# A change to a kernel

A Trainium2 kernel in raw Bass. Each change is traced through the code before it is run; then its result is given, and at the end why.

## The inputs

From the reference program:

~~~python
D_MODEL = 1024
BATCH = 1
SEQ = 1024
DEPTH = 1
D_MIX = D_MODEL
N_BRANCH = 3
LRU_HEADS = 4
LRU_BLOCK = D_MIX // LRU_HEADS
LRU_CONV_WIDTH = 4
LRU_C = 8.0
HGRN_HEADS = 8
HGRN_DK = D_MIX // HGRN_HEADS
HGRN_DV = D_MIX // HGRN_HEADS
HGRN_CHUNK = 64
GATE_CLIP = 30.0
CONF_WIDTH = 31
MEM_LEN = 256
XA_HEADS = 4
XA_HEAD_DIM = D_MODEL // XA_HEADS
D_FF = 4 * D_MODEL
EPS = 1e-6
IN_SPLIT_SIZES = (D_MIX, D_MIX,
                  D_MIX, D_MIX, D_MIX, D_MIX,
                  D_MIX, D_MIX,
                  N_BRANCH * D_MODEL)
N_IN = sum(IN_SPLIT_SIZES)
kernel_name = "hybrid_rglru_hgrn2_conformer_block"
~~~

The reference program's inputs, by name, type and shape:

~~~text
x: float32 [1, 1024, 1024]
mem: float32 [1, 256, 1024]
hgrn_lower_bounds: float32 [1, 1024]
norm_pre_mix: float32 [1, 1024]
norm_post_mix: float32 [1, 1024]
w_in: float32 [1, 1024, 11264]
lru_conv_w: float32 [1, 4, 1024]
lru_conv_b: float32 [1, 1024]
lru_wx: float32 [1, 4, 256, 256]
lru_bx: float32 [1, 1024]
lru_wa: float32 [1, 4, 256, 256]
lru_ba: float32 [1, 1024]
lru_lambda: float32 [1, 1024]
hgrn_norm_g: float32 [1, 128]
conf_dw_w: float32 [1, 31, 1024]
conf_dw_b: float32 [1, 1024]
conf_ln_g: float32 [1, 1024]
conf_ln_b: float32 [1, 1024]
w_branch: float32 [1, 3, 1024, 1024]
w_mix_out: float32 [1, 1024, 1024]
norm_pre_xa: float32 [1, 1024]
norm_post_xa: float32 [1, 1024]
mem_norm_g: float32 [1, 1024]
xa_wq: float32 [1, 1024, 1024]
xa_wkv: float32 [1, 1024, 2048]
xa_wo: float32 [1, 1024, 1024]
norm_pre_mlp: float32 [1, 1024]
norm_post_mlp: float32 [1, 1024]
mlp_w1: float32 [1, 1024, 4096]
mlp_w2: float32 [1, 4096, 1024]
~~~

## The kernel

This version passes the check below. Parts that the changes do not touch are left out, as marked.

~~~python
from contextlib import ExitStack
import concourse.bass as bass
from concourse import mybir
F32 = mybir.dt.float32
F32R = mybir.dt.float32r
U8 = mybir.dt.uint8
ACT = mybir.ActivationFunctionType
ALU = mybir.AluOpType
AX_X = mybir.AxisListType.X
P = 128
D = 1024
T = 1024
M = 256
KB = D // P
HALF = T // 2
QUARTER = HALF // 2
KEPT = KB // 2
CHUNK = 128
NCH = T // CHUNK
LEVELS = 7
TIME_ORDER = (0, 1, 2, 3, 7, 6, 5, 4)
CW, LW = 31, 4
FFB = 4
EPS = 1e-6
# ... lines 25 to 28 left out
XA_SCALE = float(D // XA_HEADS) ** -0.5
MT = M // P
ST = HALF // P
(G_PRE_MIX, G_POST_MIX, G_PRE_XA, G_POST_XA, G_PRE_MLP, G_POST_MLP, G_MEM, HLB, LRU_B, LRU_BX,
# ... lines 33 to 35 left out
NP = CONF_W + CW
# ... lines 37 to 60 left out
class Steps:
    def __init__(self, eng, sem):
        self.eng, self.sem, self.base, self.k = eng, sem, 0, 0
    def at(self, ins):
        ins.then_inc(self.sem, 1)
        self.k += 1
        return self.base + self.k
    def wait(self, value):
        self.eng.wait_ge(self.sem, value)
    def loop(self, per, start=0):
        self.per, self.start, self.before = per, start, self.base + self.k
# ... lines 72 to 82 left out
def build(nc, xT, memT, wall, lru_gates, params, masks, ident_in, out):
    with ExitStack() as ctx:
        def sem(name):
            return ctx.enter_context(nc.semaphore(name))
        def sems(name, n=2):
            return [sem(f"{name}{i}") for i in range(n)]
        origin = -(-nc.sbuf_base // 64) * 64
        def at(name, offset, shape, dt=F32):
            return nc.alloc_sbuf_tensor_at(name, shape, dt, offset=origin + offset)
        ROW = T * 4
        HROW = HALF * 4
        ident = at("ident", 0, [P, P])
        ones = at("ones", 512, [P, P], F32R)
        par = at("par", 1472, [P, KB, NP])
# ... lines 97 to 105 left out
        HT = WGT + 6 * ROW
# ... lines 107 to 109 left out
        CONV = HT + 16 * ROW
# ... lines 111 to 119 left out
        ARENA = CONV + 2 * UB + 7 * ROW
        kv_sb = [at(f"kv{i}", CONV + 2 * i * ROW, s, F32R) for i, s in
                 enumerate(([P, KB, M], [P, KB, M], [P, MT, D], [P, MT, D]))]
# ... lines 123 to 128 left out
        xx = [at(f"xx{h}", CONV + h * 4 * ROW, [P, KB, HALF]) for h in range(2)]
# ... lines 130 to 179 left out
        xs_end = at("xs_end", HT, [P, 4, 2, HALF])
        xs_of = (xs_mix, xs_mix, xs_xa, xs_xa, xs_xa, xs_end)
        nacc = [at(f"nacc{h}", ARENA + 18 * ROW + h * HROW, [P, HALF]) for h in range(2)]
        rn = [at(f"rn{h}", ARENA + 19 * ROW + h * HROW, [P, HALF]) for h in range(2)]
# ... lines 184 to 187 left out
        vh, vl = (at(f"v_{s}", HT + (4 + 2 * i) * ROW, [P, MT, D], F32R) for i, s in enumerate(("hi", "lo")))
# ... lines 189 to 191 left out
        keep_hi, keep_lo = (at(f"keep_{s}", ARENA + i * KEPT * ROW, [P, KEPT, KB, P], F32R) for i, s in enumerate(("hi", "lo")))
        ps = [ctx.enter_context(nc.psum_tensor(f"ps{u}", [P, T], F32)) for u in range(2)]
        xa = ctx.enter_context(nc.psum_tensor("xa", [P, T], F32))
# ... lines 195 to 197 left out
        def key_bank(n):
            return ps[n % 2][:, n // 2 % 2 * HALF:n // 2 % 2 * HALF + M]
        def score_bank(st):
            return (xb[:, 0:M], xb[:, HALF:HALF + M], ps[0][:, 0:M], ps[1][:, 0:M])[st]
        def value_bank(i, dt):
            return ps[dt][:, HALF:] if i < 2 * XA_HEADS - 1 else xb[:, dt * HALF:(dt + 1) * HALF]
        stat = [xa[:, h * HALF:(h + 1) * HALF] for h in range(2)]
        def half_bank(u, r):
            return ps[u][:, r * HALF:(r + 1) * HALF]
# ... lines 207 to 214 left out
        x_d = dram("x_d", [D, T])
# ... lines 216 to 220 left out
        def quarter(q):
            return slice(q * QUARTER, (q + 1) * QUARTER)
        def end_pair(m0, q, t):
            return m0 + t // 2 + (2 * q if t >= KEPT else 0)
        def end_squares(q, t):
            return KB + t + 1 + (KEPT * q if t >= KEPT else 0)
        def end_sums(q, t):
            return KB - 2 + t + (3 * q if t >= KEPT else 0)
        def pc(c, j):
            return par[:, bass.ds(c, 1), j]
# ... lines 231 to 233 left out
        par_in, ident_loaded, mask_in, mem_in = sem("par_in"), sem("ident_loaded"), sem("mask_in"), sems("mem_in")
# ... lines 235 to 237 left out
        k_scaled = sem("k_scaled")
        w_split = sem("w_split")
        w_high = sem("w_high")
        mm_done = sem("mm_done")
        evac = sems("evac")
        dve_step, act_step = sem("dve_step"), sem("act_step")
        exps_ready = sem("exps_ready")
        consts_ready = sem("consts_ready")
        mem_sq_done, mem_acc_done, mem_stat, mem_rt = sem("mem_sq_done"), sem("mem_acc_done"), sem("mem_stat"), sem("mem_rt")
        mem_scaled, mem_normed = sem("mem_scaled"), sem("mem_normed")
        kv_hi_done, keys_stored, kv_stored, cmu_clear = sem("kv_hi_done"), sem("keys_stored"), sem("kv_stored"), sem("cmu_clear")
        xsq_done, xacc_done, x_stat, x_rt = sem("xsq_done"), sem("xacc_done"), sem("x_stat"), sem("x_rt")
        h_normed, h_hi_done, h_split = sem("h_normed"), sem("h_hi_done"), sem("h_split")
        conv_done, conv_stored, glu_stored, glu_loaded = sem("conv_done"), sem("conv_stored"), sem("glu_stored"), sems("glu_loaded")
        lg_loaded, lg_split, xc_ready, xc_hi_done, lru_split = (sem(s) for s in ("lg_loaded", "lg_split", "xc_ready", "xc_hi_done", "lru_split"))
        lmm_done, lgate_done, la_ready, ldec_done, lm_ready, lmult_done, ylru_ready = (
            sem(s) for s in ("lmm_done", "lgate_done", "la_ready", "ldec_done", "lm_ready", "lmult_done", "ylru_ready"))
        ylru_stored = sem("ylru_stored")
        hsig, hsigq, hsigg, diag_done, lv_ready, lv_done, lv_free = (
            sem(s) for s in ("hsig", "hsigq", "hsigg", "diag_done", "lv_ready", "lv_done", "lv_free"))
        vtr_done, vtok_done, kr_ready, ktr_done, krt_done, ds_done, state_ready = (
            sem(s) for s in ("vtr_done", "vtok_done", "kr_ready", "ktr_done", "krt_done", "ds_done", "state_ready"))
        out_done, osq_done, osq_hi_done, osq_split, oc_done, hstat_done, hrt_done, hy_ready, hy_stored, hy_free = (
            sem(s) for s in ("out_done", "osq_done", "osq_hi_done", "osq_split", "oc_done", "hstat_done", "hrt_done", "hy_ready", "hy_stored", "hy_free"))
        gate_stored = sems("gate_stored")
        csum_ready, cmean_mm, cdev_ready, cdev_sq, cvar_ready, cvar_mm, cstd_ready = (
            sem(s) for s in ("csum_ready", "cmean_mm", "cdev_ready", "cdev_sq",
                             "cvar_ready", "cvar_mm", "cstd_ready"))
        cdev_loaded, y_loaded = sems("cdev_loaded", KB // 2), sems("y_loaded")
        y_pre, y_hi_done, y_split = (sem(s) for s in ("y_pre", "y_hi_done", "y_split"))
        g_loaded = sems("g_loaded")
        mg_hi_done, mg_split = (sem(s) for s in ("mg_hi_done", "mg_split"))
        sq_done, sum_used, root_cols = sem("sq_done"), sem("sum_used"), sem("root_cols")
        nacc_ready, nstat_done, nrt_done = sems("nacc_ready"), sems("nstat_done"), sems("nrt_done")
        xs_loaded = sems("xs_loaded", 4)
        x_new, xnsq_done, xn_used, x_stored = (sem(s) for s in ("x_new", "xnsq_done", "xn_used", "x_stored"))
        hn_hi_done, hx_split = sem("hn_hi_done"), sem("hx_split")
        q_hi_done, k_loaded, v_loaded = sem("q_hi_done"), sem("k_loaded"), sem("v_loaded")
        sc_done, nmax_ready, exp_done, total_ready, p_ready, tr_done, pt_hi_done, pt_split, pv_done, o_hi_done, o_split = (
            sem(s) for s in ("sc_done", "nmax_ready", "exp_done", "total_ready", "p_ready", "tr_done", "pt_hi_done", "pt_split",
# ... lines 278 to 283 stand in the diff
        def turned(x, n):
            return x[:, 0:HALF] if n == 0 else x[:, HALF:T][:, ::-1]
        block = ctx.enter_context(nc.Block())
        @block.tensor
        def _(pe):
            def mm3(out, wh, wl, xh, xl, start, stop):
                nc.tensor.matmul(out, wh, xh, start=start, stop=False)
                nc.tensor.matmul(out, wh, xl, start=False, stop=False)
                return nc.tensor.matmul(out, wl, xh, start=False, stop=stop)
            def take(m, u):
                pe.wait_ge(w_split, 2 * (m - M0) + u + 1)
                pe.wait_ge(evac[u], m)
            def product(u, out, hi, lo, cols=slice(None)):
                for k in range(KB):
                    mm = mm3(out, w_hi[:, u, k], w_lo[:, u, k], hi[:, k, cols], lo[:, k, cols], k == 0, k == KB - 1)
                return mm
            def half_of(u, n):
                cols = slice(n * HALF, (n + 1) * HALF)
                return product(u, ps[u][:, cols], h_hi, h_lo, cols)
            def quarter_of(u, n, a):
                cols = slice(n * HALF, (n + 1) * HALF)
                for k in range(a * KB // 2, (a + 1) * KB // 2):
                    mm = mm3(ps[u][:, cols], w_hi[:, u, k], w_lo[:, u, k], h_hi[:, k, cols], h_lo[:, k, cols], k == 0, k == KB - 1)
# ... lines 307 to 332 left out
            def values_tile(n):
                slot, group, pair = KV_SLOT[n % 4], (n - KB) // 4, n % 4
                pe.wait_ge(kvw_loaded[slot], 16 * (n // 4 + 1))
                for mt in range(MT):
                    if n in (KB, KB + 4):
                        pe.wait_ge(evac[mt], KB // 2 - 1 + group)
                    for k in range(2):
                        mm = nc.tensor.matmul(ps[mt][:, group * HALF:(group + 1) * HALF],
# ... lines 341 to 357 left out
            for i in runs(pe, KB):
                m = N_CONF // 2 + i
                if first(i):
                    pe.wait_ge(w_split, 1)
                    pe.wait_ge(evac[0], KB // 2 + 2)
                    for k in range(KB):
                        pe.wait_ge(h_split, k + 1)
                        mm3(ps[0][:, 0:HALF], w_hi[:, 0, k], w_lo[:, 0, k], h_hi[:, k, 0:HALF], h_lo[:, k, 0:HALF], k == 0, k == KB - 1)
# ... lines 366 to 505 left out
            def post_stat(c):
                h, q = c % 2, 2 * (c // 2) + 1
                pe.wait_ge(nacc_ready[h], q)
                if c < 4:
                    nc.tensor.matmul(stat[h], ones[:].bitcast(F32), nacc[h][:], start=True, stop=True).then_inc(nstat_done[h], 1)
                    return
                squares_total(h, slice(0, HALF), KB)
            def squares_total(h, cols, squares):
                nc.tensor.matmul(stat[h][:, cols], ones[:].bitcast(F32), nacc[h][:, cols], start=True, stop=False)
                pe.wait_ge(ysq_done, squares)
                nc.tensor.matmul(stat[h][:, cols], ones[:].bitcast(F32), sqm[:, 1, cols], start=False, stop=True).then_inc(nstat_done[h], 1)
            def quarter_total(q):
                pe.wait_ge(nacc_ready[1], 5 + q)
                squares_total(1, quarter(q), end_squares(q, KB - 1))
            def last_block(n0):
                m0 = n0 // 2
                for j in range(KEPT // 2):
                    half_pair(m0 + j, j, hx_hi[1], hx_lo[1])
                for q in range(2):
                    cols = quarter(q)
                    for t in range(KEPT, KB):
# ... lines 527 to 530 left out
                        for k in range(KB):
                            mm = mm3(half_bank(u, m % 2)[:, 0:QUARTER], keep_hi[:, t - KEPT, k], keep_lo[:, t - KEPT, k],
                                     hx_hi[1][:, k, cols], hx_lo[1][:, k, cols], k == 0, k == KB - 1)
                        mm.then_inc(mm_done, 1)
                        if q and t == KEPT:
                            quarter_total(0)
                quarter_total(1)
            def pre_stat(c):
                h, q = c % 2, 2 * (c // 2) + 2
                pe.wait_ge(nacc_ready[h], q)
                nc.tensor.matmul(stat[h], ones[:].bitcast(F32), nacc[h][:], start=True, stop=True).then_inc(nstat_done[h], 1)
# ... lines 542 to 632 left out
        def _(dve):
            v = nc.vector
            s = Steps(dve, dve_step)
            def done(ins):
                s.wait(s.at(ins))
            def low(out, full, hi):
                return v.tensor_tensor(out, full, hi.bitcast(F32), ALU.subtract)
            def scaled(out, x, gain, r):
                return v.scalar_tensor_tensor(out, x, gain, r, ALU.mult, ALU.mult)
            def newton(y, t, total, scale):
                done(v.scalar_tensor_tensor(t, total, EPS / scale, t, ALU.add, ALU.mult))
                return v.scalar_tensor_tensor(y, t, 1.5, y, ALU.subtract, ALU.mult)
            def add(out, a, b):
                return v.tensor_tensor(out, a, b, ALU.add)
            def mul(out, a, b):
                return v.tensor_tensor(out, a, b, ALU.mult)
            def sub(out, a, b):
                return v.tensor_tensor(out, a, b, ALU.subtract)
            def affine(out, x, a, b):
                return v.tensor_scalar(out, x, a, b, ALU.mult, ALU.add)
# ... lines 653 to 656 left out
            v.memset(eps, EPS)
            def negated(gain):
                return v.tensor_scalar(der[:, NEG + NEG_GAINS.index(gain)], par[:, :, gain], -1.0, None, ALU.mult)
            dve.wait_ge(par_in, 16)
            done(negated(G_MEM))
            for i in range(2):
                dve.wait_ge(mem_in[i], 16)
                rows = slice(4 * i, 4 * i + 4)
                v.tensor_tensor(mem_g[:, rows], mem[:, rows],
                                der[:, NEG + NEG_GAINS.index(G_MEM), rows].rearrange("p (k o) -> p k o", o=1).to_broadcast([P, 4, M]),
                                ALU.mult).then_inc(mem_scaled, 1)
            dve.wait_ge(mem_sq_done, 2)
            v.tensor_reduce(m_acc[:], mem_sq[:].rearrange("p k m -> p m k"), AX_X, ALU.add).then_inc(mem_acc_done, 1)
            dve.wait_ge(mem_rt, 1)
            done(newton(m_r[:], m_acc[:], xa[:, 0:M], 1.0 / D))
            def token_scales():
# ... lines 673 to 675 left out
                v.tensor_reduce(m_rt[:], m_id[:], AX_X, ALU.add).then_inc(mem_normed, 1)
                for gain in NEG_GAINS[1:]:
                    done(negated(gain))
            def derived():
                LB, LB1, CA, TE, TW, TZ, TZ2, TP, TM, TR = (der[:, i] for i in range(10))
                sub(TM, par[:, :, HLB], par[:, :, HLB]).then_inc(consts_ready, 1)
# ... lines 682 to 684 left out
                done(sub(LB, TM, TM))
                affine(LB1, LB, -1.0, 1.0)
                done(v.tensor_scalar(TZ, TW, 2.0, None, ALU.add))
# ... lines 688 to 691 left out
                for c in (13, 11, 9, 7, 5, 3):
                    done(v.scalar_tensor_tensor(TP, TP, 1.0 / c, TZ2, ALU.add, ALU.mult))
                done(v.scalar_tensor_tensor(TP, TP, 1.0, TZ, ALU.add, ALU.mult))
                done(v.tensor_scalar(TM, par[:, :, LRU_LAM], -1.0, 0.0, ALU.mult, ALU.max))
                done(v.scalar_tensor_tensor(TM, TP, 2.0, TM, ALU.mult, ALU.add))
# ... lines 697 to 706 left out
            def square_sums(k):
# ... lines 708 to 710 left out
                else:
                    dve.wait_ge(xacc_done, k)
                    ins = add(x_acc[:], x_acc[:], xsq[:, k % 2])
# ... lines 714 to 722 left out
            def values_low(group, mt):
# ... lines 724 to 726 left out
                v.scalar_tensor_tensor(kv_sb[3][:, mt, cols], ps[mt][:, cols], m_rt[:, mt:mt + 1],
                                       kv_sb[2][:, mt, cols].bitcast(F32), ALU.mult, ALU.subtract).then_inc(evac[mt], 2)
            dve.wait_ge(x_rt, 1)
            done(newton(x_r[:], x_acc[:], xb[:], 1.0 / D))
            for j in range(KB // 2):
                for u in range(2):
                    t = 2 * j + u
                    scaled(ht[:, u], x_sb[:, t], neg_gain(G_PRE_MIX, t), x_r[:]).then_inc(h_normed, 1)
# ... lines 735 to 745 left out
            def conv_taps(src, c, taps, base):
                for j in taps:
                    w = pc(c, CONF_W + j)
                    acc = cacc[j % 2][:]
                    if j == CW - 1:
                        s.wait(base + j - 1)
                        ins = v.scalar_tensor_tensor(cout[:], src[:, j:j + T], w, acc, ALU.mult, ALU.add)
                    elif j >= 2:
                        s.wait(base + j - 1)
                        ins = v.scalar_tensor_tensor(acc, src[:, j:j + T], w, acc, ALU.mult, ALU.add)
# ... lines 756 to 764 left out
            def conv_end(q, stored, last, even=cout, odd=cacc[1]):
                s.wait(last)
                add(cout[:], even[:], odd[:]).then_inc(conv_done, 1)
# ... lines 768 to 770 left out
                add(cmu[:], cmu[:], cout[:]).then_inc(csum_ready, 1)
# ... lines 772 to 774 left out
            def glu(m, p):
                dve.wait_ge(evac[0], m + 1)
                dve.wait_ge(mm_done, 2 * m + 2)
                mul(ub[p][:, PAD:], ps[1][:], sigb[:]).then_inc(evac[1], 1)
            s.loop(CW)
            for i in runs(dve, KB // 2 - 1):
# ... lines 781 to 794 left out
                last = conv_taps(ub[0], 2 * i, range(16, CW), base)
                conv_end(i, not first(i), last)
# ... lines 797 to 807 left out
            for b in range(KB // 2):
                m = N_LRU // 2 + 2 * b
                for p in range(2):
# ... lines 811 to 813 left out
                    for j in range(1, LW):
                        ins = v.scalar_tensor_tensor(lxc[:, p], lxb[p][:, j:j + T], pc(c, LRU_W + j), lxc[:, p], ALU.mult, ALU.add)
# ... lines 816 to 829 left out
                for p in range(2):
                    dve.wait_ge(ldec_done, 2 * b + p + 1)
                    v.scalar_tensor_tensor(ltanh[:, p], lsq[:, p], 1.0, ltanh[:, p], ALU.add, ALU.mult).then_inc(lm_ready, 1)
                for p in range(2):
# ... lines 834 to 836 left out
                    s.wait(s.at(v.tensor_tensor_scan(lga[:, p], ldec[:, p], lgx[:, p], 0.0, ALU.mult, ALU.add)))
# ... lines 838 to 852 left out
            def queries(h, l, last):
                c = 2 ** (l - 1)
                s.wait(last)
# ... lines 856 to 873 left out
            def states(h):
# ... lines 875 to 877 left out
                for c in range(1, NCH - 1):
                    ch = slice(c * CHUNK, (c + 1) * CHUNK)
                    end = TIME_ORDER[c] * CHUNK + (CHUNK - 1 if c < NCH // 2 else 0)
                    ins = v.scalar_tensor_tensor(hg["state"][:, ch], hg["state"][:, (c - 1) * CHUNK:c * CHUNK],
                                                 f[:, end:end + 1], xa[:, ch], ALU.mult, ALU.add)
# ... lines 883 to 892 left out
            def normed_output(h, gated):
                dve.wait_ge(hrt_done, h)
                done(newton(hg["rt"][:], hg["nw"][:], xa[:], 1.0 / P))
                s.wait(gated)
                mul(gg[:], gg[:], hg["rt"][:]).then_inc(hy_ready, 1)
            def head(h):
# ... lines 899 to 902 left out
                for n in range(2):
                    ins = v.tensor_scalar(zc[:, n * HALF:(n + 1) * HALF], turned(ps[0], n), CLIP, -CLIP, ALU.min, ALU.max)
# ... lines 905 to 912 left out
                done(v.scalar_tensor_tensor(f[:], sn[:], lb, sp_[:], ALU.mult, ALU.add))
# ... lines 914 to 916 left out
                last = s.at(v.memset(right(b, 1), 1.0))
# ... lines 918 to 921 left out
                for n in range(2):
                    ins = v.scalar_tensor_tensor(q[:, n * HALF:(n + 1) * HALF], turned(ps[1], n), DK_SCALE, turned(hg["qs"], n),
# ... lines 924 to 926 left out
                queries(h, 1, last)
                last = widen(h, 1)
                dve.wait_ge(ylru_stored, 16 * KB // 2)
                queries(h, 2, last)
# ... lines 931 to 933 left out
                v.tensor_tensor(hg["attn"][:].rearrange("p (n c) -> p n c", c=CHUNK), xb[:].rearrange("p (n c) -> p n c", c=CHUNK),
                                ident[:].rearrange("p (o c) -> p o c", o=1).to_broadcast([P, NCH, CHUNK]), ALU.mult).then_inc(lv_free, 1)
# ... lines 936 to 938 left out
                for l in range(2, LEVELS):
                    last = widen(h, l)
                    if l > 2:
                        dve.wait_ge(lv_done, LEVELS * h + l - 2)
                    queries(h, l + 1, last)
# ... lines 944 to 948 left out
                v.scalar_tensor_tensor(gg[:], ps[1][:], pc(h, HG_G), sp_[:], ALU.mult, ALU.mult).then_inc(evac[1], 1)
# ... lines 950 to 964 left out
            last = conv_taps(ub[1], KB - 2, range(CW), s.base + s.k)
            conv_end(KB // 2 - 1, True, last)
# ... lines 967 to 979 left out
            for i in range(KB // 2):
# ... lines 981 to 983 left out
                if i < KB // 2 - 1:
                    last = conv_taps(ub[i % 2], 2 * i + 1, range(CW), base)
                else:
# ... lines 987 to 990 left out
                    last = conv_taps(ub[i % 2], 2 * i + 1, range(25, CW), base)
                conv_end(i + KB // 2, True, last)
# ... lines 993 to 1000 left out
            def deviations(j):
                dve.wait_ge(cdev_loaded[j], 16)
                for u in range(2):
                    t = 2 * j + u
                    v.scalar_tensor_tensor(cdev[:, t], xa[:], 1.0 / D, cdev[:, t], ALU.mult, ALU.subtract).then_inc(cdev_ready, 1)
            def variance(j):
                for u, buf in enumerate(csq):
# ... lines 1008 to 1011 left out
                    else:
                        dve.wait_ge(cvar_ready, t)
                        ins = add(xb[:] if t < KB - 1 else crs[:], xb[:], buf[:])
                    ins.then_inc(cvar_ready, 1)
            for q in range(24):
# ... lines 1017 to 1025 left out
                for u in range(2):
# ... lines 1027 to 1030 left out
                    else:
                        done(mul(bank, bank, slot[:, u]))
                        dve.wait_ge(evac[u], N_BR // 2 + pair_ahead(q) + 1)
                        add(total, total, bank).then_inc(evac[u], 1)
# ... lines 1035 to 1042 left out
                if q == 10:
                    dve.wait_ge(cstd_ready, 1)
                    done(v.scalar_tensor_tensor(crt[:], xa[:], EPS * D, crt[:], ALU.add, ALU.mult))
                    done(v.scalar_tensor_tensor(xb[:], crt[:], 1.5, crs[:], ALU.subtract, ALU.mult))
            mixed_low(23)
            def post_sums(c, j):
                h = c % 2
                for u in range(2):
# ... lines 1051 to 1056 left out
                    if t < KB - 1:
                        add(sums[h], sums[h], sqm[:, u]).then_inc(sum_used, 1)
                    else:
                        add(nacc[h][:], sums[h], sqm[:, u]).then_inc(nacc_ready[h], 1)
            def root(c, q):
                h = c % 2
                dve.wait_ge(nrt_done[h], q)
                done(newton(rn[h][:], nacc[h][:], stat[h], 1.0 / D))
            def root_in_bank(c, q):
                h = c % 2
                dve.wait_ge(nrt_done[h], q)
                done(v.scalar_tensor_tensor(nacc[h][:], stat[h], EPS * D, nacc[h][:], ALU.add, ALU.mult))
                done(v.scalar_tensor_tensor(stat[h], nacc[h][:], 1.5, rn[h][:], ALU.subtract, ALU.mult))
            def residual(c, j):
                h = c % 2
                pair = xx[h][:, 2 * j:2 * j + 2]
                if c < 4:
# ... lines 1074 to 1076 left out
                    both = stat[h].rearrange("p (o n) -> p o n", o=1).to_broadcast([P, 2, HALF])
                    last = s.at(mul(pair, pair, both))
                else:
                    for u in range(2):
                        t = 2 * j + u
                        last = s.at(scaled(xx[h][:, t], xx[h][:, t], par[:, t, G_POST_MLP:G_POST_MLP + 1], stat[h]))
                s.wait(last)
                dve.wait_ge(xs_loaded[j], 16 * (c + 1))
                sub(pair, xs_of[c][:, j], pair).then_inc(x_new, 1)
            def pre_low(c, j):
                h, gain = c % 2, (G_PRE_XA, G_PRE_MLP)[c // 2]
                hi, lo = ((hx_hi, hx_lo), (yb_hi, yb_lo))[c // 2]
                for u in range(2):
                    t = 2 * j + u
                    dve.wait_ge(hn_hi_done, KB * c + t + 1)
                    ins = v.scalar_tensor_tensor(lo[h][:, t], xx[h][:, t], par[:, t, gain:gain + 1], hi[h][:, t].bitcast(F32),
                                                 ALU.mult, ALU.subtract)
                ins.then_inc(hx_split, 1)
            def pre_sums(c, j):
# ... lines 1096 to 1098 left out
                if j == 0:
                    ins = add(sums[h], sq[:, 0], sq[:, 1])
                else:
                    dve.wait_ge(xn_used, 3 * c + j)
                    done(add(sums[h], sums[h], sq[:, 0]))
                    ins = add(sums[h] if j < 3 else nacc[h][:], sums[h], sq[:, 1])
                ins.then_inc(xn_used if j < 3 else nacc_ready[h], 1)
            def chain(c, pair):
# ... lines 1107 to 1127 left out
                if c < 3:
                    root(c, q + 1)
# ... lines 1130 to 1135 left out
            def token_roots(h):
                cols = slice(4 * h, 4 * h + 4)
                view = nacc[h][:].rearrange("p (s n) -> p s n", n=P)
                done(v.tensor_tensor(view, rn[h][:].rearrange("p (s n) -> p s n", n=P),
                                     ident[:].rearrange("p (o n) -> p o n", o=1).to_broadcast([P, ST, P]), ALU.mult))
                done(v.tensor_reduce(der[:, 15, cols], view, AX_X, ALU.add))
# ... lines 1142 to 1193 left out
            def up_relu(m, h, b, j, r):
                for u in range(2):
# ... lines 1196 to 1199 left out
                    v.scalar_tensor_tensor(sqm[:, u], half_bank(u, r), 0.0, rn[h][:], ALU.max, ALU.mult).then_inc(evac[u], 1)
# ... lines 1201 to 1223 left out
            def down_tile(m, h, j, r, u):
                t = bass.ds(2 * j + u, 1)
                dve.wait_ge(mm_done, 2 * m + u + 1)
                add(xx[h][:, t], xx[h][:, t], half_bank(u, r)).then_inc(evac[u], 1)
# ... lines 1228 to 1230 left out
            def last_sum(h, t):
                if t < 1:
                    return
                dve.wait_ge(ysq_done, KB * h + t + 1)
                if t > 1:
                    dve.wait_ge(ysum_done, (KB - 2) * h + t - 1)
                ins = add(sums[h] if t < KB - 2 else nacc[h][:], sums[h], sqm[:, t % 2])
# ... lines 1238 to 1240 left out
                    dve.sem_inc(nacc_ready[h], 1)
            def end_tile(m0, q, t):
                cols = quarter(q) if t >= KEPT else slice(0, HALF)
                m, u = end_pair(m0, q, t), t % 2
                dve.wait_ge(mm_done, 2 * m + u + 1)
                add(xx[1][:, t, cols], xx[1][:, t, cols], half_bank(u, m % 2)[:, 0:cols.stop - cols.start]).then_inc(evac[u], 1)
            def end_sum(q, t):
                cols = quarter(q) if t >= KEPT else slice(0, HALF)
                dve.wait_ge(ysq_done, end_squares(q, t))
                if t > 1:
                    dve.wait_ge(ysum_done, end_sums(q, t) - 1)
                ins = add(sums[1][:, cols] if t < KB - 2 else nacc[1][:, cols], sums[1][:, cols], sqm[:, t % 2, cols])
                ins.then_inc(ysum_done, 1)
                if t == KB - 2:
                    dve.wait_ge(ysum_done, end_sums(q, t))
                    dve.sem_inc(nacc_ready[1], 1)
# ... lines 1257 to 1271 stand in the diff
                    end_tile(m0, 0, t)
                    if t > 1:
                        end_sum(0, t - 1)
                for t in range(KEPT, KB):
                    end_tile(m0, 1, t)
                    if t > KEPT:
                        end_sum(1, t - 1)
                    if t == KEPT + 1:
                        quarter_root(0)
# ... lines 1281 to 1289 stand in the diff
                for kind, b in MLP_ORDER:
                    if kind == "up" and b == 0:
                        (last_chain if h else chain)(3 + h, lambda j: first_up(m0, h, j))
                        up_low(h, 0, 3)
                    elif kind == "up":
                        wait_sum(m0)
                        with dve.Fori(0, KB // 4) as i:
                            for r in range(2):
                                up_relu(m0 + 2 * i + r, h, b, 2 * i + r, r)
                                up_low(h, b, 2 * i + r)
                        if h == 0 and b == 1:
                            root(3, 4)
                    elif 0 < b < FFB - 1:
                        wait_sum(m0)
                        with dve.Fori(0, KB // 4) as i:
                            for r in range(2):
                                down_out(m0 + 2 * i + r, h, 2 * i + r, r)
# ... lines 1307 to 1315 left out
        def _(act):
            a = nc.scalar
            s = Steps(act, act_step)
            def done(ins):
                s.wait(s.at(ins))
            def copy(out, x, scale=1.0):
                return a.activation(out, x, ACT.Copy, scale=scale)
            def rsqrt(y, t, x, scale):
                done(a.activation(y, x, ACT.Abs_reciprocal_sqrt, bias=eps, scale=scale))
                return a.activation(t, y, ACT.Square, scale=(scale / 2) ** 0.5)
# ... lines 1326 to 1329 left out
            rsqrt(m_r[:], m_acc[:], xa[:, 0:M], 1.0 / D).then_inc(mem_rt, 1)
# ... lines 1331 to 1336 left out
            for n in range(KB):
                act.wait_ge(k_scaled, n + 1)
                copy(kv_sb[0][:, n], k_t[:, n % 2]).then_inc(kv_hi_done, 1)
                square(n)
            def values_high(group):
                act.wait_ge(mem_normed, 1)
                act.wait_ge(mm_done, KB + 4 * (group + 1))
                for mt in range(MT):
                    cols = slice(group * HALF, (group + 1) * HALF)
                    a.activation(kv_sb[2][:, mt, cols], ps[mt][:, cols], ACT.Identity, scale=m_rt[:, mt:mt + 1]).then_inc(kv_hi_done, 1)
            act.wait_ge(x_stat, 1)
            rsqrt(x_r[:], x_acc[:], xb[:], 1.0 / D).then_inc(x_rt, 1)
            for t in range(KB):
                act.wait_ge(h_normed, t + 1)
                copy(h_hi[:, t], ht[:, t % 2]).then_inc(h_hi_done, 1)
# ... lines 1352 to 1355 left out
            done(a.activation(der[:, 4], par[:, :, LRU_LAM], ACT.Abs))
            a.activation(der[:, 3], der[:, 8], ACT.Exp)
            a.activation(der[:, 4], der[:, 4], ACT.Exp, scale=-1.0).then_inc(exps_ready, 1)
            act.wait_ge(keys_stored, 32)
            with act.Fori(0, KB) as c:
# ... lines 1361 to 1363 left out
                a.activation(sigb[:], ps[0][:], ACT.Sigmoid).then_inc(evac[0], 1)
            def gelu(m, p):
                act.wait_ge(mm_done, 2 * m + p + 3)
                a.activation(lgel[:, p], ps[p][:], ACT.Gelu_apprx_tanh).then_inc(evac[p], 1)
            s.loop(2)
            for b in runs(act, KB // 2):
                s.body(b)
                m = N_LRU // 2 + 2 * b
                for p in range(2):
                    act.wait_ge(mm_done, 2 * m + p + 1)
                    copy(lxb[p][:, LW - 1:], ps[p][:]).then_inc(evac[p], 1)
                if not first(b):
                    act.wait_ge(ylru_ready, 2 * b)
                for p in range(2):
                    act.wait_ge(xc_ready, 2 * b + p + 1)
                    copy(lxc_hi[:, p], lxc[:, p]).then_inc(xc_hi_done, 1)
# ... lines 1380 to 1386 left out
                for p in range(2):
                    act.wait_ge(la_ready, 2 * b + p + 1)
                    a.activation(ltanh[:, p], lga[:, p], ACT.Tanh, scale=-1.0)
# ... lines 1390 to 1396 left out
            def state_keys(h):
                act.wait_ge(ktr_done, h)
                last = (NCH - 1) * CHUNK
                copy(hg["krt"][:, 0:last], xa[:, 0:last]).then_inc(krt_done, 1)
            def output(h):
# ... lines 1402 to 1407 left out
                copy(osq_hi, hg["osq"][:]).then_inc(osq_hi_done, 1)
                for n in range(2):
                    ins = copy(hg["oc"][:, n * HALF:(n + 1) * HALF], turned(xb, n))
# ... lines 1411 to 1414 left out
            def head(h):
# ... lines 1416 to 1419 left out
                for out_, sign in ((hg["sp"], 1.0), (hg["sn"], -1.0)):
                    a.activation(out_[:], hg["zc"][:], ACT.Sigmoid, scale=sign).then_inc(hsig, 1)
# ... lines 1422 to 1424 left out
                a.activation(hg["qs"][:], ps[1][:], ACT.Sigmoid).then_inc(hsigq, 1)
# ... lines 1426 to 1428 left out
                for n in range(2):
                    ins = copy(hg["vt"][:, n * HALF:(n + 1) * HALF], turned(ps[0], n))
# ... lines 1431 to 1433 left out
                a.activation(hg["sp"][:], ps[1][:], ACT.Sigmoid).then_inc(hsigg, 1)
                act.wait_ge(vtr_done, h + 1)
                copy(hg["vtok"][:], xa[:]).then_inc(vtok_done, 1)
# ... lines 1437 to 1444 left out
            def branch_high(p):
                idx, j = divmod(p, 4)
                y = yst[p % 2]
                if BR_ORDER[idx][0] == 2:
                    for u in range(2):
                        act.wait_ge(y_pre, KB * BR_ORDER[idx][1] + 2 * j + u + 1)
                        c = 2 * j + u
                        last = s.at(a.activation(y[:, u], y[:, u], ACT.Silu, bias=pc(c, CONF_LB), scale=pc(c, CONF_G)))
                    s.wait(last)
                else:
                    act.wait_ge(y_loaded[p % 2], 16 * (p // 2 + 1))
                copy(yb_hi[idx % 2][:, 2 * j:2 * j + 2], y[:]).then_inc(y_hi_done, 1)
            for i in range(4):
                for r in range(3):
                    for u, buf in enumerate((sigb, gbuf)):
# ... lines 1460 to 1463 left out
                        a.activation(buf[:], ps[u][:], ACT.Sigmoid).then_inc(evac[u], 1)
# ... lines 1465 to 1468 left out
            def mixed_high(q):
                h, j = BR_ORDER[q // 4][1], q % 4
                for u in range(2):
                    t = 2 * j + u
                    act.wait_ge(evac[u], N_BR // 2 + q + 1)
                    copy(hx_hi[h][:, t], macc[h][:, t]).then_inc(mg_hi_done, 1)
            for q in range(24):
# ... lines 1476 to 1489 left out
                if q == 10:
                    act.wait_ge(cvar_mm, 1)
                    rsqrt(crs[:], crt[:], xa[:], 1.0 / D).then_inc(cstd_ready, 1)
            mixed_high(23)
            def post_evict(c, j):
# ... lines 1495 to 1502 left out
                for u in range(2):
# ... lines 1504 to 1510 left out
                    a.activation(xx[h][:, t], half_bank(u, j % 2), ACT.Identity, scale=par[:, t, gain:gain + 1]).then_inc(evac[u], 1)
            def norm_root(c, q):
                h = c % 2
                act.wait_ge(nstat_done[h], q)
                rsqrt(rn[h][:], nacc[h][:], stat[h], 1.0 / D).then_inc(nrt_done[h], 1)
            def load_residual(c, j):
                act.dma_start(xs_of[c][:, j], rows_pair(xT if c < 2 else x_d, j, c % 2)).then_inc(xs_loaded[j], 16)
            def new_x(c, j):
                h = c % 2
                act.wait_ge(x_new, 4 * c + j + 1)
                pair = xx[h][:, 2 * j:2 * j + 2]
# ... lines 1522 to 1528 left out
                for u in range(2):
                    t = 2 * j + u
                    a.activation(hi[:, t], xx[h][:, t], ACT.Identity, scale=par[:, t, gain:gain + 1]).then_inc(hn_hi_done, 1)
# ... lines 1532 to 1562 left out
            def query_high(h, t):
                act.wait_ge(mm_done, N_Q + KB * h + t + 1)
                copy(yb_hi[h][:, t], half_bank(t % 2, t // 2 % 2)).then_inc(q_hi_done, 1)
# ... lines 1566 to 1577 left out
            def exponentials(i):
                if i >= 2:
                    act.wait_ge(tr_done, MT * (i - 1))
                for st in range(ST):
# ... lines 1582 to 1586 left out
                    a.activation(prob[i % 2][:, st], score_bank(st), ACT.Exp, bias=small[:, 4 + c % 4:5 + c % 4], scale=der[:, 15, col:col + 1],
# ... lines 1588 to 1595 left out
            for i in range(2 * XA_HEADS):
                h, hd = divmod(i, XA_HEADS)
                for mt in range(MT):
# ... lines 1599 to 1601 left out
                    copy(pt_hi[:, mt], xa[:, mt * HALF:(mt + 1) * HALF]).then_inc(pt_hi_done, 1)
                if i + 2 < 2 * XA_HEADS:
                    exponentials(i + 2)
                for dt in range(2):
                    act.wait_ge(pv_done, 2 * i + dt + 1)
                    copy(yb_hi[h][:, 2 * hd + dt], value_bank(i, dt)).then_inc(o_hi_done, 1)
            act.wait_ge(o_split, 4 * XA_HEADS)
            for j in range(4):
                post_evict(2, j)
            chain(2, lambda j: post_evict(3, j))
            def up_square(m, h, b, j):
                for u in range(2):
                    act.wait_ge(evac[u], m + 1)
                    a.activation(sqm[:, u], sqm[:, u], ACT.Square).then_inc(ffsq_done, 1)
                for u in range(2):
                    n = KB * (FFB * h + b) + 2 * j + u
                    act.wait_ge(ffsq_done, n + 1)
                    copy(hx_hi[b % 2][:, bass.ds(2 * j + u, 1)], sqm[:, u]).then_inc(ff_hi_done, 1)
            def end_square(m0, q, t):
                cols = quarter(q) if t >= KEPT else slice(0, HALF)
                act.wait_ge(evac[t % 2], end_pair(m0, q, t) + 1)
# ... lines 1623 to 1628 stand in the diff
                rsqrt(rn[1][:, cols], nacc[1][:, cols], stat[1][:, cols], 1.0 / D).then_inc(nrt_done[1], 1)
            for h in range(2):
                m0 = (N_MLP + h * 2 * FFB * KB) // 2
                for kind, b in MLP_ORDER:
                    if kind == "up" and b == 0:
                        if h:
                            act.wait_ge(mm_done, 2 * m0)
                            for j in range(4):
                                load_residual(4, j)
                        (last_chain if h else chain)(3 + h, lambda j: up_square(m0 + j, h, b, j))
                    elif kind == "up":
                        with act.Fori(0, KB // 2) as j:
                            up_square(m0 + j, h, b, j)
                        if h == 0 and b == 1:
                            norm_root(3, 4)
                    elif b == 0:
                        act.wait_ge(x_stored, 16 * 16)
                        with act.Fori(0, KB // 4) as i:
                            for r in range(2):
                                j = 2 * i + r
                                for u in range(2):
                                    act.wait_ge(mm_done, 2 * (m0 + j) + u + 1)
                                    copy(xx[h][:, bass.ds(2 * j + u, 1)], half_bank(u, r)).then_inc(evac[u], 1)
                    elif b == FFB - 1 and h:
                        act.wait_ge(mm_done, 2 * m0)
                        for j in range(4):
# ... lines 1655 to 1664 stand in the diff
                            act.wait_ge(evac[t % 2], m0 + t // 2 + 1)
                            if t > 2:
                                act.wait_ge(ysum_done, (KB - 2) * h + t - 2)
                            a.activation(sqm[:, t % 2] if t else sums[h], xx[h][:, t], ACT.Square).then_inc(ysq_done, 1)
                    m0 += KB // 2
        @block.gpsimd
        def _(pool):
            nc.gpsimd.memset(small[:, 12:13], 0.0).then_inc(w_high, 1)
            pool.wait_ge(w_high, 1)
            def split(i, u, prior):
                pool.wait_ge(w_loaded[u], 16 * i + 16)
                pool.wait_ge(mm_done, prior)
                nc.gpsimd.tensor_tensor(small[:, 13:14], small[:, 12:13], small[:, 12:13], ALU.add)
                nc.gpsimd.tensor_scalar(w_hi[:, u], w_raw[:, u], 1.0, 1.0, ALU.mult, ALU.mult).then_inc(w_high, 1)
                pool.wait_ge(w_high, 2 * i + u + 2)
                nc.gpsimd.tensor_tensor(w_lo[:, u], w_raw[:, u], w_hi[:, u].bitcast(F32), ALU.subtract).then_inc(w_split, 1)
            def weighted(i):
                for pair in range(2):
                    pool.wait_ge(total_ready, 2 * i + pair + 1)
                    p = prob[i % 2][:, 2 * pair:2 * pair + 2]
                    total = small[:, 8 + 2 * pair:10 + 2 * pair].rearrange("p (s o) -> p s o", o=1).to_broadcast([P, 2, M])
                    nc.gpsimd.tensor_tensor(p, p, total, ALU.mult).then_inc(p_ready, 1)
            wo = (N_WO - N_CONF) // 2
            for i in runs(pool, wo):
                for u in range(2):
                    split(i, u, 2 * (M0 + i) + u - 1 if not first(i) else 2 * (M0 + i) + 2 * u - 2)
            split(wo, 0, N_WO - 1)
            for i in range(XA_HEADS):
                weighted(i)
            split(wo, 1, N_WO)
            for i in range(XA_HEADS, 2 * XA_HEADS):
                weighted(i)
            with pool.Fori(wo + 1, (N_END - KEPT - N_CONF) // 2) as i:
                for u in range(2):
                    split(i, u, 2 * (M0 + i) + u - 1)
            pool.wait_ge(mm_done, N_MLP + 6 * KB)
            for t in range(KEPT):
                n = N_END - KEPT + t - N_CONF
                pool.wait_ge(w_loaded[t % 2], 16 * (n // 2) + 16)
# ... lines 1704 to 1709 stand in the diff
                if type(m) is not int or m > M0:
                    sp.wait_ge(w_split, 2 * (m - M0) + u - 1)
                sp.dma_start(w_raw[:, u], wall[bass.ds(2 * m + u - shift, 1)].rearrange("o p n -> p (o n)")).then_inc(w_loaded[u], 16)
            def weight_tiles(n0, n1, shift=0):
                with sp.Fori(n0 // 2, n1 // 2) as m:
                    for u in range(2):
                        weights(m, u, shift)
            def weights_of(m, q):
                weights(m + q // 2, q % 2)
            def kv_weights(n):
                slot = KV_SLOT[n % 4]
                if n >= 4:
                    sp.wait_ge(mm_done, n - 3)
                sp.dma_start(w_kv[:, slot], wall[n:n + 1].rearrange("o p n -> p (o n)")).then_inc(kvw_loaded[slot], 16)
            def mem_half(i):
                sp.dma_start(mem[:, 4 * i:4 * i + 4], memT[i * HALF:(i + 1) * HALF].rearrange("(k p) m -> p k m", p=P)).then_inc(mem_in[i], 16)
            sp.dma_start(par[:], params).then_inc(par_in, 16)
# ... lines 1727 to 1862 left out
            for n in (N_MIX, N_MIX + KB, N_Q):
                shift += KB if n == N_MIX + KB else 0
                weight_tiles(n, n + KB, shift)
            shift += KB
            kv_in = ((kh, k_loaded), (kl, k_loaded), (vh, v_loaded), (vl, v_loaded))
            for t in range(KB):
                weights((N_Q + KB) // 2 + t // 2, t % 2, shift)
                if t == KB // 2:
                    sp.wait_ge(mm_done, N_Q + KB)
                if t >= KB // 2:
                    q = t - KB // 2
                    buf, loaded = kv_in[q]
                    sp.dma_start(buf[:].bitcast(F32).rearrange("p a b -> p (a b)"), kv_d[q]).then_inc(loaded, 16)
            weight_tiles(N_WO, N_WO + KB, shift)
            weight_tiles(N_WO + KB, N_MLP, shift + KB)
            shift += KB
# ... lines 1879 to 1886 stand in the diff
def kernel(x, mem, hgrn_lower_bounds, norm_pre_mix, norm_post_mix, w_in, lru_conv_w, lru_conv_b, lru_wx, lru_bx,
           lru_wa, lru_ba, lru_lambda, hgrn_norm_g, conf_dw_w, conf_dw_b, conf_ln_g, conf_ln_b, w_branch, w_mix_out,
           norm_pre_xa, norm_post_xa, mem_norm_g, xa_wq, xa_wkv, xa_wo, norm_pre_mlp, norm_post_mlp, mlp_w1, mlp_w2):
    import numpy as np
    import concourse.bacc as bacc
    from concourse.bass_utils import run_bass_kernel_spmd
    f32 = np.float32
    def tiles(w):
        w = np.asarray(w, f32)
        return w.reshape(KB, P, -1, P).transpose(2, 1, 0, 3).reshape(-1, P, KB * P)
    win = tiles(np.asarray(w_in)[0]).reshape(-1, KB, P, KB * P)
    lx, ly, hq, hf, hi, hgate, ca, cg = (win[i] for i in range(8))
    wk, wv = np.asarray(xa_wkv)[0][:, :D], np.asarray(xa_wkv)[0][:, D:]
    wv = np.asarray(wv, f32).reshape(KB // 2, 2, P, 2, HALF).transpose(3, 0, 2, 1, 4).reshape(KB, P, KB * P)
    wall = [tiles(wk), wv]
    for c in range(KB):
# ... lines 1903 to 1911 left out
    for kind, b in MLP_ORDER:
        block = slice(b * D, (b + 1) * D)
# ... lines 1914 to 1918 left out
    for j, v in ((G_PRE_MIX, norm_pre_mix), (G_POST_MIX, norm_post_mix), (G_PRE_XA, norm_pre_xa),
                 (G_POST_XA, norm_post_xa), (G_PRE_MLP, norm_pre_mlp), (G_POST_MLP, norm_post_mlp),
# ... lines 1921 to 1937 left out
    out = nc.dram_tensor("out", [D, T], F32, kind="ExternalOutput").ap()
# ... lines 1939 to 1941 left out
~~~

## The check

Each version is built for the chip and then run in the instruction-level simulator with its race detector on. The run must end, and the outputs must be finite and agree with the reference within bounds. A version can fail by a data race, a semaphore race, a deadlock, NaN or inf, wrong values, a read of memory that it has not written, or a refusal by the build. The simulator fills memory that was never written with NaN and refuses most reads of bytes that still belong to an earlier tile.

## Change 1, to the kernel above

~~~diff
--- before.py
+++ after.py
@@ -278,6 +278,8 @@
                              "pv_done", "o_hi_done", "o_split"))
         ffsq_done, ff_hi_done, ff_split, ysq_done, ysum_done = (sem(s) for s in ("ffsq_done", "ff_hi_done", "ff_split", "ysq_done", "ysum_done"))
         out_stored = sem("out_stored")
+        end_root, end_gain, end_scaled, end_x = (
+            sem(x) for x in ("end_root", "end_gain", "end_scaled", "end_x"))
         def pairs(x, at0, step, n, skip, c, one=1):
             x = x[:]
             return bass.AP(x.tensor, x.offset + at0, [x.ap[0], [step, 2], [skip, n], [one, c]])
@@ -1257,15 +1259,23 @@
             def quarter_root(q):
                 cols = quarter(q)
                 dve.wait_ge(nrt_done[1], 5 + q)
-                done(newton(rn[1][:, cols], nacc[1][:, cols], stat[1][:, cols], 1.0 / D))
+                done(v.scalar_tensor_tensor(nacc[1][:, cols], stat[1][:, cols], EPS * D, nacc[1][:, cols], ALU.add, ALU.mult))
+                if q:
+                    done(v.scalar_tensor_tensor(ps[1][:, HALF:HALF + QUARTER], nacc[1][:, cols], 1.5, rn[1][:, cols], ALU.subtract, ALU.mult))
+                v.scalar_tensor_tensor(rn[1][:, cols], nacc[1][:, cols], 1.5, rn[1][:, cols], ALU.subtract, ALU.mult).then_inc(end_root, 1)
+                if not q:
+                    dve.wait_ge(end_root, 1)
             def quarter_residual(q, j):
                 cols = quarter(q)
-                for t in (2 * j, 2 * j + 1):
-                    last = s.at(scaled(xx[1][:, t, cols], xx[1][:, t, cols], par[:, t, G_POST_MLP:G_POST_MLP + 1], rn[1][:, cols]))
+                pair = xx[1][:, 2 * j:2 * j + 2, cols]
+                root = ps[1][:, HALF:HALF + QUARTER] if q else rn[1][:, cols]
+                to = ps[j % 2][:, j // 2 * HALF:(j // 2 + 1) * HALF].rearrange("p (t n) -> p t n", t=2) if q else pair
+                for u in range(2):
+                    t = 2 * j + u
+                    last = s.at(scaled(to[:, u], xx[1][:, t, cols], par[:, t, G_POST_MLP:G_POST_MLP + 1], root))
                 s.wait(last)
                 dve.wait_ge(xs_loaded[j], 16 * 6)
-                pair = xx[1][:, 2 * j:2 * j + 2, cols]
-                sub(pair, xs_end[:, j, :, cols], pair).then_inc(x_new, 1)
+                sub(pair, xs_end[:, j, :, cols], to).then_inc(x_new, 1)
             def last_block(m0):
                 wait_sum(m0)
                 for t in range(KB):
@@ -1281,9 +1291,8 @@
                     if KEPT < t < KB - 1:
                         quarter_residual(0, t - KEPT - 1)
                 quarter_residual(0, 2)
-                quarter_residual(0, 3)
                 quarter_root(1)
-                for j in range(4):
+                for j in range(3):
                     quarter_residual(1, j)
             for h in range(2):
                 m0 = (N_MLP + h * 2 * FFB * KB) // 2
@@ -1623,6 +1632,11 @@
                 if t > 2 and (q == 0 or t > KEPT + 1):
                     act.wait_ge(ysum_done, end_sums(q, t - 2))
                 a.activation(sqm[:, t % 2, cols] if t else sums[1], xx[1][:, t, cols], ACT.Square).then_inc(ysq_done, 1)
+            def last_pair_gain(q):
+                act.wait_ge(ysq_done, end_squares(q, KB - 1))
+                for t in (KB - 2, KB - 1):
+                    x = xx[1][:, t, quarter(q)]
+                    a.activation(x, x, ACT.Identity, scale=par[:, t, G_POST_MLP:G_POST_MLP + 1]).then_inc(end_gain, 1)
             def quarter_norm(q):
                 cols = quarter(q)
                 act.wait_ge(nstat_done[1], 5 + q)
@@ -1655,10 +1669,12 @@
                             load_residual(5, j)
                         for t in range(KB):
                             end_square(m0, 0, t)
+                        last_pair_gain(0)
                         for t in range(KEPT, KB):
                             end_square(m0, 1, t)
                             if t == KEPT:
                                 quarter_norm(0)
+                        last_pair_gain(1)
                         quarter_norm(1)
                     elif b == FFB - 1:
                         for t in range(KB):
@@ -1704,6 +1720,15 @@
                 nc.gpsimd.tensor_scalar(keep_hi[:, t], w_raw[:, t % 2], 1.0, 1.0, ALU.mult, ALU.mult).then_inc(w_high, 1)
                 pool.wait_ge(w_high, n + 2)
                 nc.gpsimd.tensor_tensor(keep_lo[:, t], w_raw[:, t % 2], keep_hi[:, t].bitcast(F32), ALU.subtract).then_inc(w_split, 1)
+            pool.wait_ge(xs_loaded[3], 16 * 6)
+            for q in range(2):
+                pair = xx[1][:, KB - 2:KB, quarter(q)]
+                root = rn[1][:, quarter(q)].rearrange("p (o n) -> p o n", o=1).to_broadcast([P, 2, QUARTER])
+                pool.wait_ge(end_gain, 2 * q + 2)
+                pool.wait_ge(end_root, q + 1)
+                nc.gpsimd.tensor_tensor(pair, pair, root, ALU.mult).then_inc(end_scaled, 1)
+                pool.wait_ge(end_scaled, q + 1)
+                nc.gpsimd.tensor_tensor(pair, xs_end[:, 3, :, quarter(q)], pair, ALU.subtract).then_inc(end_x, 1)
         @block.sync
         def _(sp):
             def weights(m, u, shift=0):
@@ -1879,8 +1904,11 @@
             weight_tiles(N_MLP, N_MLP + 2 * FFB * KB, shift)
             weight_tiles(N_MLP + 2 * FFB * KB, N_END, shift + 2 * FFB * KB)
             for q in range(2):
-                for j in range(4):
-                    sp.wait_ge(x_new, 4 * (5 + q) + j + 1)
+                for j in (0, 1, 3, 2):
+                    if j == 3:
+                        sp.wait_ge(end_x, q + 1)
+                    else:
+                        sp.wait_ge(x_new, 20 + 3 * q + j + 1)
                     rows = out[2 * j * P:(2 * j + 2) * P, HALF + q * QUARTER:HALF + (q + 1) * QUARTER]
                     sp.dma_start(rows.rearrange("(t p) n -> p t n", p=P), xx[1][:, 2 * j:2 * j + 2, quarter(q)]).then_inc(out_stored, 16)
             sp.wait_ge(out_stored, 16 * 12)
~~~

### Trace

1. The diff, hunk by hunk.
- Four new semaphores: `end_root`, `end_gain`, `end_scaled`, `end_x`.
- `quarter_root`: `newton` is written out. For q=1 the root is also put in `ps[1][:, HALF:HALF+QUARTER]`. The `rn[1]` write increments `end_root`.
- `quarter_residual`: for q=1 the root comes from `ps[1]` and the scaled pair goes to a PSUM bank `to`. For q=0 it stays in place.
- DVE `last_block`: pair 3 is dropped from both quarters.
- ACT: `last_pair_gain(q)` multiplies tiles 6 and 7 of `xx[1]` by the gain in place, and is called before each later phase.
- Pool: after its last split it multiplies pair 3 by `rn[1]`, subtracts it from `xs_end[:, 3]`, and increments `end_x`.
- SP: the store order is 0, 1, 3, 2, with `x_new` thresholds 20+3q+j+1 and `end_x` for j=3.

2. Semaphore budget. The printed declarations come to about 135, with lines 235-237 left out. Four more stay under the 256 on the core, of which some are reserved. In `sem(x) for x in (...)` the `x` is local to the generator and collides with nothing.

3. `x_new` counts. `residual(c, j)` runs for c=0..4 with four pairs each, giving 20, which agrees with the old threshold `4 * (5 + q) + j + 1` = 21 for the first store. DVE now issues (0,0) at t=5, (0,1) at t=6, and (0,2) after the loop: 21, 22, 23. Then q=1 gives 24, 25, 26. SP waits q=0: 21, 22, `end_x` 1, 23; q=1: 24, 25, `end_x` 2, 26. All match the pair stored. Eight output DMAs remain, so `out_stored` reaches the same total as before and `16 * 12` is still reachable.

4. The arithmetic in `quarter_root`. `newton` did t=(total+EPS*D)*t, then y=(t-1.5)*y. The new lines are the same with `EPS / (1/D)` = `EPS * D`. The root is negative, and `sub(pair, xs_end, to)` turns that into an addition, as before. For q=1 the PSUM copy reads `rn[1]` and is closed by `done`; only then is `rn[1]` overwritten with the same value. For q=0, `dve.wait_ge(end_root, 1)` covers the read-after-write of `rn[1]` by the residuals. For q=1 no DVE line reads `rn[1]` afterwards. Sound.

5. Which PSUM banks does q=1 use? `root` is ps[1] bank 1, columns 512..767. `to` for j=0 is ps[0] columns 0..511, for j=1 ps[1] columns 0..511, for j=2 ps[0] columns 512..1023. Only j=3 would give ps[1] columns 512..1023, over the root, and `for j in range(3)` excludes it. Each `to` is viewed as [P, 2, 256], so `to[:, u]` is [P, 256], equal to `xx[1][:, t, cols]`.

6. Could PE or ACT still be in those banks? `quarter_root(1)` begins with `dve.wait_ge(nrt_done[1], 6)`. That follows ACT's `quarter_norm(1)`, which follows `nstat_done[1]` from `quarter_total(1)`, PE's last instruction in its `last_block`. DVE also waited `mm_done` for every tile in `end_tile`. ACT reads `stat[1]` in `xa` and otherwise SBUF here. DVE's own last reads of `ps` precede the first new write, with the nacc step's `done` between. No bank is shared between engines.

7. Operand legality. The Trainium skill's PSUM page allows VectorE one tensor input from PSUM. The ps[1] root step reads `nacc` and `rn`, both SBUF. `scaled(to[:, u], xx, par, root)` has one PSUM tensor; `sub(pair, xs_end, to)` has one; the nacc step has `stat` only. All PSUM writes are fp32. The Pool operands `xx`, `rn` and `xs_end` are all SBUF, and the broadcast of `rn` to [P, 2, 256] has the form already used in `weighted`. ACT Identity with a [P,1] scale is the form of `post_evict`.

8. `last_pair_gain`. `end_squares(0, 7)` = 8+7+1 = 16: 8 squares from h=0 plus 8 from `end_square(m0, 0, t)`. `end_squares(1, 7)` = 20, after four more. Both are ACT's own earlier increments, so no cycle arises, and the squares of the raw values are complete before the in-place gain. Are the DVE writes ordered before it? `end_square` waited `evac[t % 2]` for t=6 and t=7, each incremented by `end_tile`. Does anything later need raw `xx`? `end_sum` reads `sums[1]` and `sqm`, and PE reads `nacc` and `sqm`. Nothing does.

9. ACT's gain on quarter 0 and DVE's `end_tile(m0, 1, 6)` both touch tile 6 of `xx[1]`. That writes columns 256..511 of tile 6, while the gain writes 0..255. The bytes are disjoint. Pool's q=0 pair has a row gap holding quarter 1 of tile 6, but the access pattern does not name those bytes.

10. Pool q=0. `end_gain` ≥ 2 means both ACT tiles of quarter 0; `end_root` ≥ 1 means the final `rn[1][:, 0:256]`. Could ACT's `quarter_norm(1)` rewrite `rn[1]` under the Pool read? It writes columns 256..511 only. The multiply increments `end_scaled` and the subtract waits for q+1, covering the dependency even across Q7 cores. For q=1, `end_gain` 4 and `end_root` 2: DVE's second increment is on the final `rn[1]` write. If Pool is late, the gains of quarter 1 touch other bytes. DVE no longer accesses pair 3 after its `end_tile` calls, and those precede the gain through `evac`.

11. `xs_loaded[3]`. `load_residual(c, 3)` for c=0..5 gives 96 = `16 * 6`, all of the increments. The c=5 loads are issued after `act.wait_ge(mm_done, 2 * m0)`. Does that need Pool past its new wait? The new wait sits after all splits, including the KEPT ones, so PE is never starved. The next Pool waits need ACT and DVE, neither of which waits on a new Pool semaphore. Only SP waits on `end_x`, after its weight loads. No cycle.

12. Stores. SP waits for `end_x` before reading pair 3, and a quarter once stored is not written again: q=1 touches other columns. Storing 3 before 2 cannot block DVE, because DVE waits for no output store in these lines. Lines of `last_block` between the hunks are printed.

13. Values. Pair 3 is now (x·gain)·root on ACT and Pool rather than one fused DVE step. That is the same product up to fp32 rounding, then subtracted from the same residual.

14. Weighing. No fault was met. The riskiest new access is the in-place gain on `xx[1]` tiles 6 and 7, feeding Pool. It is closed by `act.wait_ge(ysq_done, end_squares(q, KB - 1))` together with `pool.wait_ge(end_gain, 2 * q + 2)`. Next comes the PSUM root, kept clear by `range(3)`. The forecast is a pass.

Verdict before the run: it passes the check (chance of passing: 90 in 100).

### Result

The version passed the check. It also gave the right result on a Trainium2 chip.

## Why change 1 passed

A near version failed with a data race:

~~~text
PsumBankConflict: PSUM bank conflict (core 0): Activation READ(xa) and the earlier DVE READ(xa) both use PSUM bank 5, partitions 0-31, and nothing orders them: the earlier instruction is DVE instruction #1619 and engine Activation is only synchronized with DVE instructions through #1617.
[cut]
~~~

From that version to this one (the hunks that bear on the fault; 2 others are left out):

~~~diff
--- before.py
+++ after.py
@@ -1261,13 +1261,17 @@
                 dve.wait_ge(nrt_done[1], 5 + q)
                 done(v.scalar_tensor_tensor(nacc[1][:, cols], stat[1][:, cols], EPS * D, nacc[1][:, cols], ALU.add, ALU.mult))
-                v.scalar_tensor_tensor(stat[1][:, cols], nacc[1][:, cols], 1.5, rn[1][:, cols], ALU.subtract, ALU.mult).then_inc(end_root, 1)
-                dve.wait_ge(end_root, q + 1)
+                if q:
+                    done(v.scalar_tensor_tensor(ps[1][:, HALF:HALF + QUARTER], nacc[1][:, cols], 1.5, rn[1][:, cols], ALU.subtract, ALU.mult))
+                v.scalar_tensor_tensor(rn[1][:, cols], nacc[1][:, cols], 1.5, rn[1][:, cols], ALU.subtract, ALU.mult).then_inc(end_root, 1)
+                if not q:
+                    dve.wait_ge(end_root, 1)
             def quarter_residual(q, j):
                 cols = quarter(q)
                 pair = xx[1][:, 2 * j:2 * j + 2, cols]
+                root = ps[1][:, HALF:HALF + QUARTER] if q else rn[1][:, cols]
                 to = ps[j % 2][:, j // 2 * HALF:(j // 2 + 1) * HALF].rearrange("p (t n) -> p t n", t=2) if q else pair
                 for u in range(2):
                     t = 2 * j + u
-                    last = s.at(scaled(to[:, u], xx[1][:, t, cols], par[:, t, G_POST_MLP:G_POST_MLP + 1], stat[1][:, cols]))
+                    last = s.at(scaled(to[:, u], xx[1][:, t, cols], par[:, t, G_POST_MLP:G_POST_MLP + 1], root))
                 s.wait(last)
                 dve.wait_ge(xs_loaded[j], 16 * 6)
@@ -1634,7 +1638,4 @@
                     x = xx[1][:, t, quarter(q)]
                     a.activation(x, x, ACT.Identity, scale=par[:, t, G_POST_MLP:G_POST_MLP + 1]).then_inc(end_gain, 1)
-            def root_copy(q):
-                act.wait_ge(end_root, q + 1)
-                copy(rn[1][:, quarter(q)], stat[1][:, quarter(q)]).then_inc(end_root_copied, 1)
             def quarter_norm(q):
                 cols = quarter(q)
@@ -1674,9 +1675,6 @@
                             if t == KEPT:
                                 quarter_norm(0)
-                            if t == KEPT + 1:
-                                root_copy(0)
                         last_pair_gain(1)
                         quarter_norm(1)
-                        root_copy(1)
                     elif b == FFB - 1:
                         for t in range(KB):
~~~

The easiest place to break was the bank of `stat[1]`, which is in `xa`. Per the Trainium skill's PSUM page, two engines may not use one bank and quadrant together, even when both only read; the message applies that rule.

In the near version the root stayed in `stat[1]`. DVE's `scaled(..., stat[1][:, cols])` read it while ACT's `root_copy` read the same bank after only `act.wait_ge(end_root, q + 1)`. That wait covers the root write, not the later DVE reads. This fits ACT being synchronized through #1617 but not #1619. The message does not name the pair: likely `root_copy(0)` against a residual read.

Here the residuals read `root = ps[1][:, HALF:HALF + QUARTER] if q else rn[1][:, cols]`, and ACT's copy is gone, since DVE writes `rn[1]` itself for Pool. DVE touches `stat[1]` only in the `nacc` step, closed by `done`.

The q=0 `nacc` step precedes `end_sum(1, 6)`, whose `nacc_ready[1]` increment lets PE's `quarter_total(1)` write the bank. ACT's `quarter_norm(1)` waits for `nstat_done[1]` after that. The q=1 DVE read waits for `nrt_done[1]` at 6. The other q=1 accesses use `ps` banks after PE's last tile, and `range(3)` keeps them off the root.

The trace in hindsight. The forecast was right. Steps 5 and 6 decided it for the `ps` banks. Step 6 is false in "No bank is shared between engines": PE writes, ACT reads and DVE reads `stat[1]`, and PE also writes the `ps` banks that DVE uses. What holds is order, through `nacc_ready[1]`, `nstat_done[1]`, `nrt_done[1]` and `mm_done`. The trace never followed DVE's q=0 read of `stat[1]` to ACT's q=1 read, the bank where the near version failed. Step 11's six loads of `xs_loaded[3]` rest partly on left-out lines; the result settles that the wait is met. The other counts hold: 21 to 26 for `x_new`, 16 and 20 for `end_squares`.

To carry over. When a result shared by DVE and ACT is kept in a PSUM bank, list every access of both engines to that bank, reads included, and check that a semaphore orders each cross-engine pair; a wait on the write does not cover the writer's later reads.
